# A change to a kernel

A Trainium2 kernel in Tile. Each change is traced through the code before it is run; then its result is given, and at the end why.

## The inputs

From the reference program:

~~~python
D_MODEL = 1024
BATCH = 1
SEQ = 256
DEPTH = 1
SSM_GROUP = 16
SSM_STATE = 64
SSM_WIDTH = D_MODEL // 2
SSM_GROUPS = SSM_WIDTH // SSM_GROUP
HEAD_DIM = 64
N_HEADS = D_MODEL // HEAD_DIM
N_KV = N_HEADS // 4
HPG = N_HEADS // N_KV
ATTN_WIDTH = N_HEADS * HEAD_DIM
KV_WIDTH = N_KV * HEAD_DIM
CMP_BLOCK = 32
CMP_STRIDE = 16
CMP_HIDDEN = 4 * HEAD_DIM
SLC_BLOCK = 64
SLC_TOPK = 16
WINDOW = 512
Q_CHUNK = 64
FORCED_SCORE = 1e4
IN_WIDTH = ATTN_WIDTH + 6 * KV_WIDTH + 3 * N_HEADS + SSM_WIDTH + 2 * D_MODEL
N_GROUPS = 4
EXP_PER_GROUP = 8
N_EXPERTS = N_GROUPS * EXP_PER_GROUP
TOPK_IN_GROUP = 2
D_EXPERT = D_MODEL // 4
MOE_BLOCK = 128
EPS = 1e-6
NEG = -1e30
kernel_name = "hybrid_s5_nsa_hmoe_adaln"
~~~

The reference program's inputs, by name, type and shape:

~~~text
x: float32 [1, 256, 1024]
c: float32 [1, 1024]
ada_w: float32 [1, 1024, 6144]
ada_b: float32 [1, 6144]
norm1_g: float32 [1, 1024]
w_in: float32 [1, 1024, 5168]
ssm_lam_re: float32 [1, 32, 64]
ssm_lam_im: float32 [1, 32, 64]
ssm_log_dt: float32 [1, 32]
ssm_b_re: float32 [1, 32, 64, 16]
ssm_b_im: float32 [1, 32, 64, 16]
ssm_c_re: float32 [1, 32, 16, 64]
ssm_c_im: float32 [1, 32, 16, 64]
ssm_d: float32 [1, 32, 16]
ssm_w_glu: float32 [1, 512, 512]
ssm_w_o: float32 [1, 512, 1024]
nsa_cmp_pos: float32 [1, 2, 32, 64]
nsa_cmp_w1: float32 [1, 2, 2048, 256]
nsa_cmp_w2: float32 [1, 2, 256, 64]
nsa_w_o: float32 [1, 1024, 1024]
w_out: float32 [1, 1024, 1024]
norm2_g: float32 [1, 1024]
moe_w_group: float32 [1, 1024, 4]
moe_b_group: float32 [1, 4]
moe_w_expert: float32 [1, 1024, 32]
moe_b_expert: float32 [1, 32]
moe_w_gate: float32 [1, 32, 1024, 256]
moe_w_up: float32 [1, 32, 1024, 256]
moe_w_down: float32 [1, 32, 256, 1024]
final_g: float32 [1024]
~~~

## The kernel

This version passes the check below. Parts that the changes do not touch are left out, as marked.

~~~python
import math
from contextlib import ExitStack, nullcontext
import concourse.bass as bass
import concourse.tile as tile
from concourse import mybir
from concourse.bass import ds
from concourse._compat import with_exitstack
F32 = mybir.dt.float32
F32R = mybir.dt.float32r
BF16 = mybir.dt.bfloat16
AF = mybir.ActivationFunctionType
ALU = mybir.AluOpType
AX = mybir.AxisListType
PSUM = bass.MemoryType.PSUM
L = 256
D = 1024
EPS = 1e-6
NEG = -1e30
PI = math.pi
MAGIC = 12582912.0
GELU_C = math.sqrt(2.0 / math.pi)
CAP = 64
NE = 32
NW = 4
BLOCKS = [(e, 2, 64) for e in range(0, NW, 2)] + [(e, 4, 32) for e in range(NW, NE, 4)]
GROUPS = [BLOCKS[i:i + 2] for i in range(0, len(BLOCKS), 2)]
NA, NE_, ND, NF, NG = 5, 1, 3, 5, 3
POOL_LO = (("vs", 0), ("vs", 1), ("q1", 0))
_PK = {}
# ... lines 30 to 37 left out
NPK = _n
# ... lines 39 to 41 left out
WIN = ["ks", "kw", "vs", "vw", "q0", "q1", "q2", "q3",
       "ga0", "gs0", "ga1", "gs1", "ga2", "gs2", "ga3", "gs3"]
@with_exitstack
def hybrid(ctx: ExitStack, tc: tile.TileContext, A, out, dbg=None, stop=None):
    nc = tc.nc
    V, S, G, T = nc.vector, nc.scalar, nc.gpsimd, nc.tensor
    if dbg is None:
        def dbg(name, ap):
            return None
    def f32(ap):
        return ap.bitcast(F32)
    cp = ctx.enter_context(tc.tile_pool(name="cp", bufs=1))
    ringA = ctx.enter_context(tc.tile_pool(name="ringA", bufs=NA))
    rings = [ringA]
    turn = [0]
    def set_rings(pools):
        rings[:] = pools
        turn[0] = 0
    def room(name, e, shape, pool=None):
        if pool is None:
            pool = rings[turn[0] % len(rings)]
            turn[0] += 1
        t = pool.tile([128, 2048], F32, name=f"{name}{e}", tag="w")
        n = 1
        for s_ in shape:
            n *= s_
        v = t[:, :n]
        return v.rearrange("p (a b) -> p a b", a=shape[0]) if len(shape) == 2 else v
    def load(src, shape, name, pool=None):
        v = room(name, "", shape, pool)
        nc.sync.dma_start(v, src)
        return v
    prs = ctx.enter_context(ExitStack())
    proj = prs.enter_context(tc.tile_pool(name="proj", bufs=1))
    ssm_stack = ctx.enter_context(ExitStack())
    sp = ssm_stack.enter_context(tc.tile_pool(name="sp", bufs=1, side="right"))
    wps = ctx.enter_context(ExitStack())
    wp = wps.enter_context(tc.tile_pool(name="wp", bufs=1, side="right"))
    prep = ctx.enter_context(ExitStack())
    pp = prep.enter_context(tc.tile_pool(name="pp", bufs=1, side="right"))
    pas, pbs = ctx.enter_context(ExitStack()), ctx.enter_context(ExitStack())
    psa = pas.enter_context(tc.tile_pool(name="psa", bufs=1, space=PSUM, side="right"))
    psb = pbs.enter_context(tc.tile_pool(name="psb", bufs=1, space=PSUM))
    def bank(nm, tag):
        return (psa if tag in ("mm", "o") else psb).tile([128, 512], F32, name=nm, tag=tag, bufs={"mm": 2, "s": 3, "pt": 2, "o": 1}[tag])
    pk = cp.tile([128, NPK1], F32, name="pk")
    x = cp.tile([128, 2, D], F32, name="x")
# ... lines 89 to 92 left out
    pkb = pp.tile([128, 1024], F32, name="pkb")
    win = {}
    def load_win(nm):
        if nm not in win:
            win[nm] = load(A["win"][WIN.index(nm)], [8, 256], f"win_{nm}")
# ... lines 98 to 108 left out
    rb = cp.tile([1, 36], F32, name="rb")
    nc.sync.dma_start(rb, A["rb"])
    def P(name):
        a, b = _PK[name]
        return pk[:, a:b] if b <= NPK1 else pkb[:, a - NPK1:b - NPK1]
    Vc = sp.tile([128, 16, 2, 160], F32, name="Vc")
    V.memset(Vc, 0.0)
    bw = pp.tile([128, 16, 2, 128], F32, name="bw")
    V.memset(bw, 0.0)
    ident = cp.tile([128, 128], F32, name="ident")
    G.memset(ident, 1.0)
    G.affine_select(out=ident, in_=ident, compare_op=ALU.is_equal, fill=0.0, base=0, pattern=[[-1, 128]], channel_multiplier=1)
    identb = cp.tile([128, 128], BF16, name="identb")
    V.tensor_copy(identb, ident)
    I32 = mybir.dt.int32
    itok = pp.tile([128, 128], I32, name="itok", tag="it")
    G.iota(itok, pattern=[[1, 4], [4, 32]], base=0, channel_multiplier=0)
    tk = pp.tile([128, 128], F32, name="tk")
    V.tensor_copy(tk, itok)
    iq = cp.tile([128, 1], I32, name="iq")
    G.iota(iq, pattern=[[0, 1]], base=0, channel_multiplier=4)
    tq = cp.tile([128, 1], F32, name="tq")
# ... lines 131 to 133 left out
    icmp = cp.tile([128, 16], I32, name="icmp")
    G.iota(icmp, pattern=[[16, 16]], base=31, channel_multiplier=0)
    cend = cp.tile([128, 16], F32, name="cend")
    V.tensor_copy(cend, icmp)
    mask0 = cp.tile([128, 272], BF16, name="mask0")
# ... lines 139 to 142 left out
    maskc1 = cp.tile([128, 16], BF16, name="maskc1")
    V.tensor_scalar(cend, cend, -128.0, None, op0=ALU.add)
    V.tensor_scalar(maskc1, cend, tq, NEG, op0=ALU.is_gt, op1=ALU.mult)
    V.memset(maskc1[:, 15:16], NEG)
    rowv = cp.tile([128, 1], F32, name="rowv")
    V.tensor_scalar(rowv, tq, 31.0, None, op0=ALU.is_ge)
    onesb = cp.tile([128, 128], BF16, name="onesb")
    V.memset(onesb, 1.0)
    ltri = cp.tile([128, 128], BF16, name="ltri")
    G.affine_select(out=ltri, in_=onesb, compare_op=ALU.is_gt, fill=0.0, base=0, pattern=[[1, 128]], channel_multiplier=-1)
    it1 = pp.tile([128, 256], I32, name="it1", tag="it")
    G.iota(it1, pattern=[[1, 256]], base=1, channel_multiplier=0)
    itok1 = cp.tile([128, 256], F32, name="itok1")
    V.tensor_copy(itok1, it1)
    desc = cp.tile([128, 8], F32, name="desc")
    V.tensor_scalar(desc, itok1[:, 0:8], -1.0, 9.0, op0=ALU.mult, op1=ALU.add)
    tok1 = cp.tile([128, 2, 2], F32, name="tok1")
    for b in range(2):
        V.tensor_scalar(tok1[:, b], tq.to_broadcast([128, 2]), 128.0 * b + 1.0, None, op0=ALU.add)
    def rsqrt1(o, last, part, pool, nm):
        v_ = pool.tile([128, 1], F32, name=nm + "v")
        h_ = pool.tile([128, 1], F32, name=nm + "h")
        t_ = pool.tile([128, 1], F32, name=nm + "t")
        V.tensor_scalar(v_, last, part, 1.0 / D, op0=ALU.add, op1=ALU.mult)
        V.tensor_scalar(h_, last, part, -0.5 / D, op0=ALU.add, op1=ALU.mult)
        V.tensor_scalar(o.bitcast(I32), v_.bitcast(I32), -0.5, 1597463007.0, op0=ALU.mult, op1=ALU.add)
        for _ in range(3):
            V.scalar_tensor_tensor(t_, o, h_, o, op0=ALU.mult, op1=ALU.mult)
            V.scalar_tensor_tensor(o, t_, 1.5, o, op0=ALU.add, op1=ALU.mult)
    mp = cp
    csb = mp.tile([128, 8, 32], F32, name="csb")
    ct = mp.tile([128, 8], F32, name="ct")
    S.activation(ct, P("c"), AF.Tanh, scale=0.5)
    V.tensor_scalar(ct, ct, 0.5, 0.5, op0=ALU.mult, op1=ALU.add)
    V.tensor_mul(ct, ct, P("c"))
    V.tensor_copy(csb, ct.unsqueeze(2).to_broadcast([128, 8, 32]))
    scr = sp.tile([128, 4480], F32, name="scr")
    xn = scr[:, 0:2048].rearrange("p (b d) -> p b d", b=2)
    xnT = scr[:, 2048:4096].rearrange("p (k t) -> p k t", k=8)
    ss = mp.tile([128, 2], F32, name="ss")
    rstd = mp.tile([128, 2], F32, name="rstd")
# ... lines 184 to 192 left out
    modT = mp.tile([128, 4, 8], F32, name="modT")
    Gm = mp.tile([128, 2, 8], F32, name="Gm")
    def mod_sum(slot, vec, k, tag):
        pm_k = bank(f"pm{vec}{k}", tag)
        for j in range(2):
            for t in range(4):
                T.matmul(pm_k[32 * t:32 * t + 32, 0:256], lhsT=csb[:, 2 * t + j], rhs=slot[:, 2 * t + j], start=j == 0, stop=j == 1, tile_position=(0, 32 * t))
        ms = (pp if vec == 0 else at).tile([128, 256], F32, name=f"msk{vec}{k}", tag=f"msk{vec}", bufs=2 - vec // 2)
        S.copy(ms, pm_k[:, 0:256])
        return pm_k, ms, vec, k
    def mod_end(pm_k, ms, vec, k):
        for v in range(2):
            T.transpose(pm_k[:, 256 + 128 * v:384 + 128 * v], ms[:, 128 * v:128 * v + 128], ident)
        mr = mp.tile([128, 2], F32, name=f"mr{vec}{k}", tag="mr", bufs=2)
        V.tensor_reduce(mr, pm_k[:, 256:512].rearrange("p (v t r) -> p v t r", v=2, t=4)[:, :, :, 0], axis=AX.X, op=ALU.add)
        V.tensor_add(modT[:, vec:vec + 2, k], mr, P("ada_b").rearrange("p (v k) -> p v k", k=8)[:, vec:vec + 2, k])
        V.scalar_tensor_tensor(Gm[:, vec // 2, k:k + 1], modT[:, vec + 1, k:k + 1], 1.0, P("n1g" if vec == 0 else "n2g")[:, k:k + 1], op0=ALU.add, op1=ALU.mult)
    hTh = proj.tile([128, 8, 256], F32R, name="hTh")
    hTl = proj.tile([128, 8, 256], F32R, name="hTl")
    def flat(a_):
        return a_.rearrange("p m t -> p (m t)")
    def split(src, nm, npart=2):
        a, n = src.shape[1], src.shape[2]
        res = []
        st = a // npart
        for i in range(npart):
            s = src[:, i * st:(i + 1) * st]
            hi = proj.tile([128, 1024], F32R, name=f"{nm}h{i}", tag="whi", bufs=2)
            lo = proj.tile([128, 1024], F32R, name=f"{nm}l{i}", tag="wlo", bufs=2)
# ... lines 222 to 226 left out
        return res
    pe_last, mod_due, early, pool_last = [None], [], [True], [None]
    def mm3(o, ah, al, bh, bl, start, stop):
        T.matmul(o, lhsT=ah, rhs=bh, start=start, stop=False)
        T.matmul(o, lhsT=ah, rhs=bl, start=False, stop=False)
        pe_last[0] = T.matmul(o, lhsT=al, rhs=bh, start=False, stop=stop)
    ADA = {"vc": 8, "ks": 9, "kw": 10, "vs": 11, "vw": 12, "ng": 13, "gs1": 14, "gs3": 15,
           "q0": 16, "gs0": 17, "q1": 18, "ga0": 19, "q2": 20, "ga1": 21, "q3": 22, "ga2": 23}
    SUM = {"ga0": 16, "q2": 17, "ga1": 18, "gs2": 19, "ga2": 20, "ga3": 21, "nwo1": 22, "nwo3": 23}
    def tick(nm):
        while mod_due:
            with tc.issue_after(pe_last[0].ins):
                mod_end(*mod_due.pop(0))
        if nm in ADA:
            with tc.issue_after((pool_last if ADA[nm] > 15 else pe_last)[0].ins):
                ada_next(ADA[nm])
        if nm in SUM:
            ada_sum(SUM[nm])
    def mmtile(nm):
        return psa.tile([128, 512], F32, name=nm, tag="mm", bufs=2)
    def proj_T(nm):
        load_win(nm)
        w = split(win[nm], nm)
        o = mmtile(f"pj_{nm}").rearrange("p (m t) -> p m t", m=2)
        for k in range(8):
            for m in range(2):
                c = slice(128 * m, 128 * m + 128)
                mm3(o[:, m], w[k][0][:, c], w[k][1][:, c], hTh[:, k], hTl[:, k], k + m == 0, k + m == 8)
        tick(nm if nm != "q0" else "")
        return o
    def proj_N(nm):
        load_win(nm)
        w = split(win[nm], nm)
        o = mmtile(f"pj_{nm}").rearrange("p (m t) -> p m t", m=2)
        for k in range(8):
            for b in range(2):
                sl = slice(128 * b, 128 * b + 128)
                h_, l_ = hTh[:, k, sl], hTl[:, k, sl]
                mm3(o[:, b], h_, l_, w[k][0], w[k][1], k + b == 0, k + b == 8)
        tick(nm)
        return o
    onesc = cp.tile([128, 128], F32, name="onesc")
    V.memset(onesc, 1.0)
    agr = {}
    def ada_next(sl):
        if sl < 16:
            p_ = mod_sum(load(A["adat"][sl], [8, 256], f"ada_{sl}"), 2, sl - 8, "s")
            if early[0]:
                mod_due.append(p_)
            else:
                mod_end(*p_)
            return
        a_ = agr[sl] = late.tile([128, 256], F32, name=f"agr{sl}", tag="agr", bufs=2)
        for h in range(2):
            w = adt[:, h]
            G.dma_start(w, A["adat"][sl][:, 4 * h:4 * h + 4])
            for t in range(4):
                G.tensor_scalar(w[:, t], w[:, t], ct[:, 4 * h + t:4 * h + t + 1], 1.0, op0=ALU.mult, op1=ALU.mult)
            G.tensor_add(w[:, 0:2], w[:, 0:2], w[:, 2:4])
            if h == 0:
                G.tensor_add(a_, w[:, 0], w[:, 1])
            else:
                G.tensor_add(w[:, 0], w[:, 0], w[:, 1])
                G.tensor_add(a_, a_, w[:, 0])
    def ada_sum(sl):
        with tc.issue_after(pe_last[0].ins):
            g = sl - 16
            pr_ = bank(f"prs{g}", "s")
            g_ = gb[g // 4][:, 256 * (g % 4):256 * (g % 4) + 256]
            T.matmul(pr_[:, 0:256], lhsT=onesc, rhs=agr[sl], start=True, stop=True)
            V.tensor_add(g_, g_, pr_[:, 0:256])
    U = scr[:, 3456:4480].rearrange("p (b g c) -> p b g c", b=2, g=16)
    o4 = [mmtile(f"pj_u{i}").rearrange("p (b n) -> p b n", b=2) for i in range(2)]
    o4 += [bank(f"pj_{nm}", tag).rearrange("p (m t) -> p m t", m=2) for nm, tag in (("kc", "o"), ("vc", "s"))]
    for k in range(8):
        mod_end(*mod_sum(ada1[k], 0, k, "s"))
        hf = pp.tile([128, 256], F32, name=f"hf{k}", tag="hf", bufs=2)
        V.tensor_scalar(hf, xnT[:, k], Gm[:, 0, k:k + 1], modT[:, 0, k:k + 1], op0=ALU.mult, op1=ALU.add)
        S.activation(hTh[:, k], xnT[:, k], AF.Identity, bias=modT[:, 0, k:k + 1], scale=Gm[:, 0, k:k + 1])
        V.tensor_sub(hTl[:, k], hf, f32(hTh[:, k]))
        hi = proj.tile([128, 1024], F32R, name=f"sh{k}", tag="whi", bufs=2)
        lo = proj.tile([128, 1024], F32R, name=f"sl{k}", tag="wlo", bufs=2)
        S.copy(hi, slab[k])
        V.tensor_sub(lo, slab[k], f32(hi))
        for i in range(2):
            for b in range(2):
                sl, c = slice(128 * b, 128 * b + 128), slice(256 * i, 256 * i + 256)
                mm3(o4[i][:, b], hTh[:, k, sl], hTl[:, k, sl], hi[:, c], lo[:, c], k + b == 0, k + b == 8)
        for i in range(2, 4):
            for m in range(2):
# ... lines 317 to 325 left out
    Wt = wp.tile([128, 16, 2, 128], F32, name="Wt")
    Tt = sp.tile([128, 16, 128], F32, name="Tt")
    Vt = Vc[:, :, :, 32:160]
    pows = sp.tile([128, 5, 2, 16], F32, name="pows")
    pwA = sp.tile([128, 8, 2, 16], F32, name="pwA")
    pwB = sp.tile([128, 8, 2, 16], F32, name="pwB")
    aS = sp.tile([128, 3, 2, 2, 16], F32, name="aS")
    def tiny(name):
        return pp.tile([128, 16], F32, name=name)
    dt_ = tiny("dt_")
    lrdt, mag, th, n_, r_, q_, sn, sh_, cs_ = (tiny(n) for n in ("lrdt", "mag", "th", "n_", "r_", "q_", "sn", "sh_", "cs_"))
    ebits = pp.tile([128, 16], mybir.dt.int32, name="ebits")
    def exp_(o, a_):
        V.tensor_scalar(r_, a_, -88.2, 88.2, op0=ALU.max, op1=ALU.min)
        V.tensor_scalar(n_, r_, 1.0 / math.log(2.0), MAGIC, op0=ALU.mult, op1=ALU.add)
        V.tensor_scalar(n_, n_, -MAGIC, None, op0=ALU.add)
        V.scalar_tensor_tensor(r_, n_, -0.693359375, r_, op0=ALU.mult, op1=ALU.add)
        V.scalar_tensor_tensor(r_, n_, 2.12194440e-4, r_, op0=ALU.mult, op1=ALU.add)
        S.activation(q_, r_, AF.Tanh, scale=0.5)
        V.tensor_scalar(ebits, n_, 127.0, 8388608.0, op0=ALU.add, op1=ALU.mult)
        V.tensor_scalar(r_, q_, -1.0, 1.0, op0=ALU.mult, op1=ALU.add)
        V.reciprocal(r_, r_)
        V.scalar_tensor_tensor(r_, q_, 1.0, r_, op0=ALU.add, op1=ALU.mult)
        V.tensor_mul(o, r_, ebits.bitcast(F32))
# ... lines 350 to 360 left out
    V.tensor_scalar(q_, r_, 0.25, None, op0=ALU.mult)
# ... lines 362 to 366 left out
    for a_, b_ in ((1.0 / 120, -1.0 / 720), (-1.0 / 6, 1.0 / 24)):
        V.scalar_tensor_tensor(sn, sn, a_, sh_, op0=ALU.add, op1=ALU.mult)
        V.scalar_tensor_tensor(cs_, cs_, b_, sh_, op0=ALU.add, op1=ALU.mult)
    V.scalar_tensor_tensor(sn, sn, 1.0, q_, op0=ALU.add, op1=ALU.mult)
    V.scalar_tensor_tensor(cs_, cs_, -0.5, sh_, op0=ALU.add, op1=ALU.mult)
    V.tensor_scalar(cs_, cs_, 1.0, None, op0=ALU.add)
    for _ in range(2):
        V.tensor_mul(q_, sn, sn)
        V.scalar_tensor_tensor(sn, sn, 2.0, cs_, op0=ALU.mult, op1=ALU.mult)
# ... lines 376 to 380 left out
    def cmul2(ore, oim, ar, ai, br, bi, t1, t2, t3, t4):
        for e, o_, p_, q_, a_, b_ in ((G, ore, br, bi, t1, t2), (V, oim, bi, br, t3, t4)):
            e.tensor_mul(a_, ar, p_)
            e.tensor_mul(b_, ai, q_)
            (e.tensor_sub if e is G else e.tensor_add)(o_, a_, b_)
    def cmul(eng, ore, oim, ar, ai, br, bi, t1, t2):
        eng.tensor_mul(t1, ar, br)
        eng.tensor_mul(t2, ai, bi)
        eng.tensor_sub(ore, t1, t2)
        eng.tensor_mul(t1, ar, bi)
        eng.tensor_mul(t2, ai, br)
        eng.tensor_add(oim, t1, t2)
# ... lines 393 to 409 left out
    def bc(a):
        return a.unsqueeze(2).to_broadcast([128, 16, 16])
    def h3(a):
        return a.rearrange("p (g h) -> p g h", g=16)
    B0 = pp.tile([128, 16, 2, 32], F32, name="B0")
    G.memset(B0, 0.0)
    bcur = [[pp.tile([128, 16, 16], F32, name=f"b{r}{i}") for r in range(2)] for i in range(2)]
    gw = pp.tile([128, 2, 16, 16], F32, name="gw")
# ... lines 418 to 442 left out
    pk4 = pp.tile([128, 9, 2, 16], F32, name="pk4")
# ... lines 444 to 453 left out
    for i_ in range(3):
        if i_:
            sq, sq_ = pp.tile([128, 2, 16], F32, name=f"sq{i_}"), sq
# ... lines 457 to 461 left out
    sct = sp.tile([128, 2, 16, 8], F32, name="sct")
    sct2 = sp.tile([128, 2, 16, 8], F32, name="sct2")
    R = sp.tile([128, 3, 16, 9], F32, name="R")
# ... lines 465 to 487 left out
    skip = pp.tile([32, 16, 32], F32, name="skip")
    G.tensor_mul(skip, ident[0:32, 0:32].unsqueeze(1).to_broadcast([32, 16, 32]), P("dskip")[0:32].unsqueeze(2).to_broadcast([32, 16, 32]))
    G.memset(Tt, 0.0)
    pst = bank("pst2", "pt").rearrange("p (a b) -> p a b", a=4)
    for gi in range(4):
        for r in range(3):
            for q in range(4):
# ... lines 495 to 497 left out
                else:
                    T.matmul(pst[32 * q:32 * q + 32, gi, 0:32], lhsT=ident[0:32, 0:32], rhs=skip[:, gp], start=False, stop=True, tile_position=(0, 32 * q))
    cws = [load(A["cw1"][n], [8, 256], f"cw1_{n}") for n in range(2)]
    prep.close()
    adar = ctx.enter_context(tc.tile_pool(name="adar", bufs=1))
    adt = adar.tile([128, 2048], F32, name="adt", tag="w").rearrange("p (h t n) -> p h t n", h=2, t=4)
    ringE = ctx.enter_context(tc.tile_pool(name="ringE", bufs=NE_))
    set_rings([ringE] + [ringA] * 5)
# ... lines 506 to 513 left out
    def sc8(a):
        return a.unsqueeze(3).to_broadcast([128, 2, 16, 8])
    sctv = [sp.tile([128, 2, 16, 8], F32, name=f"sctv{i}") for i in range(2)]
    def scan():
        for k in range(1, 8):
            for gh in range(2):
                e, sa, sb, g_ = (G, sct, sct2, slice(0, 10)) if gh == 0 else (V, *sctv, slice(10, 16))
                sa, sb = sa[:, :, g_], sb[:, :, g_]
                if g_.start == g_.stop:
                    continue
                e.tensor_mul(sa, sc8(pwA[:, 1])[:, :, g_], Ls[:, k, 0:2, g_])
                e.tensor_mul(sb, sc8(pwB[:, 1])[:, :, g_], Ls[:, k, 1:3, g_])
                e.tensor_add(sa, sa, sb)
                e.tensor_add(Ls[:, k + 1, 0:2, g_], Ls[:, k + 1, 0:2, g_], sa)
                if k < 7:
                    e.tensor_copy(Ls[:, k + 1, 2, g_], Ls[:, k + 1, 0, g_])
        V.memset(R[:, :, :, 0], 0.0)
        V.tensor_copy(R[:, 0:2, :, 1:8], Ls[:, 8, 0:2, :, 0:7])
# ... lines 532 to 549 left out
    at = ap_.enter_context(tc.tile_pool(name="at", bufs=1))
    cmps = ctx.enter_context(ExitStack())
    cz = cmps.enter_context(tc.tile_pool(name="cz", bufs=1, side="right"))
    KV2 = cz.tile([128, 2, 4, 128], F32, name="KV2")
    for i, nm in enumerate(("kc", "vc")):
# ... lines 555 to 568 left out
    with tc.issue_after(kv_last.ins):
        for q in range(4):
            for jp in range(4):
                S.copy(Tt4[32 * jp:32 * jp + 32, q, :, 32 * jp:128], pst[32 * q:32 * q + 32, :, 0:128 - 32 * jp])
    def gelu2(o, ps_, tmp, tmp2, scale=None):
        S.activation(tmp, ps_, AF.Square)
        V.tensor_scalar(tmp, tmp, 0.044715, 1.0, op0=ALU.mult, op1=ALU.add)
        V.tensor_mul(tmp, tmp, ps_)
        S.activation(tmp2, tmp, AF.Tanh, scale=GELU_C)
        V.scalar_tensor_tensor(o, tmp2, 1.0, ps_, op0=ALU.add, op1=ALU.mult)
    KS = at.tile([128, 4, 528], F32R, name="KS")
    KL = at.tile([128, 4, 528], F32R, name="KL")
    for gp in range(2):
        G.memset(f32(KL[64 - 64 * gp:128 - 64 * gp].rearrange("p (m two) t -> p m two t", two=2)[:, :, gp]), 0.0)
    def keys(nm, offs):
        o = proj_T(nm)
        for gp in range(2):
            own = slice(64 * gp, 64 * gp + 64)
            for b in range(2):
                src = o[own, :, 128 * b:128 * b + 128]
                for hv in range(2):
                    hs = slice(64 * hv, 64 * hv + 64)
                    dst = KS[hs].rearrange("p (m two) t -> p m two t", two=2)[:, :, gp, offs[b]:offs[b] + 128]
                    (S.copy if hv == gp else V.tensor_copy)(dst, src)
                V.tensor_sub(KL[own].rearrange("p (m two) t -> p m two t", two=2)[:, :, gp, offs[b]:offs[b] + 128], src,
                             f32(KS[own].rearrange("p (m two) t -> p m two t", two=2)[:, :, gp, offs[b]:offs[b] + 128]))
    keys("ks", (128, 0))
    pc = psb.tile([128, 512], F32, name="pc", tag="pt", bufs=2)
    for n in range(4):
        if n > 1:
            cws.append(load(A["cw1"][n], [8, 256], f"cw1_{n}"))
        cw = cws[n]
        tick(f"cw{n}")
        blk = cz.tile([128, 2, 4, 4, 16], F32, name=f"blk{n}", tag="blk", bufs=2)
        G.memset(blk[:, :, :, :, 15:16].rearrange("p k c g o -> p k c (g o)"), 0.0)
        for kd in range(2):
            k8 = KV2[:, kd].rearrange("p g (m e) -> p e g m", e=8)
            V.tensor_tensor(blk[:, kd, :, :, 0:15], k8[:, 4 * (n % 2):4 * (n % 2) + 4, :, n // 2:n // 2 + 15],
                            P("pos")[:, 16 * kd + 4 * n:16 * kd + 4 * n + 4].unsqueeze(2).unsqueeze(3).to_broadcast([128, 4, 4, 15]), op=ALU.add)
        for c in range(4):
            for kd in range(2):
                T.matmul(pc[64 * kd:64 * kd + 64, 0:256], lhsT=blk[:, kd, c].rearrange("p g n -> p (g n)"), rhs=cw[:, 4 * kd + c],
                         start=n + c == 0, stop=n + c == 6, tile_position=(0, 64 * kd))
    ch = cz.tile([128, 256], F32, name="ch")
    ca = cz.tile([128, 256], F32, name="ca")
    cb = cz.tile([128, 256], F32, name="cb")
    gelu2(ch, pc[:, 0:256], ca, cb)
    pch = psb.tile([128, 512], F32, name="pch", tag="pt", bufs=2)
    for m in range(2):
        T.transpose(pch[:, 128 * m:128 * m + 128], ch[:, 128 * m:128 * m + 128], ident)
    hid = cz.tile([128, 2, 128], F32, name="hid")
    S.activation(hid, pch[:, 0:256], AF.Copy, scale=0.5)
    pkc = psb.tile([128, 512], F32, name="pkc", tag="pt", bufs=2)
    w2k = P("w2k").rearrange("p (m d) -> p m d", m=2)
# ... lines 623 to 631 left out
    vcn = at.tile([64, 64], F32, name="vcn")
    S.copy(vcn, pkc[0:64, 64:128])
    vcz = at.tile([64, 2, 4, 64], F32, name="vcz")
    bm = at.tile([64, 4], F32, name="bm")
    V.tensor_reduce(bm, ident[0:64, 0:64].rearrange("p (h n) -> p h n", n=16), axis=AX.X, op=ALU.add)
    rep = at.tile([64, 2, 2, 2, 16], F32, name="rep")
    for g2_ in range(2):
        for ii in range(2):
            V.tensor_copy(rep[:, g2_, ii].rearrange("p g n -> p (g n)"), ident[0:64, 32 * g2_:32 * g2_ + 32])
    pvr = psb.tile([128, 512], F32, name="pvr", tag="pt", bufs=2)
    for g2_ in range(2):
# ... lines 643 to 650 left out
    vv = at.tile([128, 2, 2, 256], F32, name="vv")
    for i, nm in enumerate(("vs", "vw")):
# ... lines 653 to 660 left out
    ogs = at.tile([48, 256], F32, name="ogs")
# ... lines 662 to 664 left out
    gt = at.tile([128, 2, 48], F32, name="gt")
    V.tensor_copy(gt, og[:, 256:384].rearrange("p (b c) -> p b c", b=2)[:, :, 0:48])
    V.tensor_scalar(gt, gt, 0.5, 0.5, op0=ALU.mult, op1=ALU.add)
    dbg("gt", gt)
    dbg("KS", f32(KS))
    stp = ap_.enter_context(tc.tile_pool(name="stp", bufs=1))
    sys_ = ctx.enter_context(ExitStack())
    sy = sys_.enter_context(tc.tile_pool(name="sy", bufs=1, side="right"))
    yTh = stp.tile([128, 4, 256], F32R, name="yTh")
    yTl = stp.tile([128, 4, 256], F32R, name="yTl")
    y_last = [None]
    def outputs(o, hb, tl):
        for jj in range(4):
            for m in range(3):
                for q in range(4):
                    gp = 8 * hb + 4 * tl + q
                    dst = o[32 * q:32 * q + 32, tl].rearrange("p (b j c) -> p j b c", b=2, j=4)[:, jj]
                    if m == 0:
                        lw, rw = Tt[:, gp, 32 * jj:32 * jj + 32], U[:, :, gp]
                    else:
                        lw, rw = Vt[:, gp, m - 1, 32 * jj:32 * jj + 32], Ls[:, 0:8, m - 1, gp].rearrange("p k s -> p s k")
                    y_last[0] = T.matmul(dst, lhsT=lw, rhs=rw, start=m == 0, stop=m == 2, tile_position=(0, 32 * q))
    for hb in range(2):
        o = bank(f"y{hb}", "s").rearrange("p (m t) -> p m t", m=2)
        for tl in range(2):
            outputs(o, hb, tl)
        of = o.rearrange("p m t -> p (m t)")
        ya = sy.tile([128, 512], F32, name=f"ya{hb}", tag="ya")
        yb = sy.tile([128, 512], F32, name=f"yb{hb}", tag="yb")
        gelu2(ya, of, ya, yb)
        S.activation(flat(yTh[:, 2 * hb:2 * hb + 2]), ya, AF.Copy, scale=0.5)
        V.scalar_tensor_tensor(flat(yTl[:, 2 * hb:2 * hb + 2]), ya, 0.5, f32(flat(yTh[:, 2 * hb:2 * hb + 2])), op0=ALU.mult, op1=ALU.subtract)
    with tc.issue_after(y_last[0].ins):
        q0 = proj_T("q0")
    early[0] = False
    sys_.close()
    ssm_stack.close()
    gbp = ctx.enter_context(tc.tile_pool(name="gbp", bufs=1, side="right"))
    gb = [gbp.tile([128, 1024], F32, name=f"gb{i}") for i in range(2)]
    for i, vec in enumerate((2, 5)):
        nc.sync.dma_start(gb[i], A["ada_b"][:, 1024 * vec:1024 * vec + 1024].to_broadcast([128, 1024]))
    lats = ctx.enter_context(ExitStack())
    late = lats.enter_context(tc.tile_pool(name="late", bufs=1, side="right"))
    oTh = late.tile([128, 8, 256], F32R, name="oTh")
    oTl = late.tile([128, 8, 256], F32R, name="oTl")
    ats = ctx.enter_context(ExitStack())
    aw = ats.enter_context(tc.tile_pool(name="aw", bufs=1, side="right"))
    def glu():
        wg_ = load(A["glu"], [4, 512], "glu")
        zs = []
        for mh in range(2):
            wg = split(wg_[:, :, 256 * mh:256 * mh + 256], f"glu{mh}", 1)
            zs.append(mmtile(f"z{mh}").rearrange("p (m t) -> p m t", m=2))
            for k in range(4):
                for m in range(2):
                    c = slice(128 * m, 128 * m + 128)
                    mm3(zs[mh][:, m], wg[k][0][:, c], wg[k][1][:, c], yTh[:, k], yTl[:, k], k + m == 0, k + m == 4)
        for mh in range(2):
            h_, l_ = flat(yTh[:, 2 * mh:2 * mh + 2]), flat(yTl[:, 2 * mh:2 * mh + 2])
            za = aw.tile([128, 768], F32, name=f"za{mh}", tag="pr", bufs=2)[:, 0:512]
            zb = aw.tile([128, 768], F32, name=f"zb{mh}", tag="pr", bufs=2)[:, 0:512]
# ... lines 726 to 731 left out
    def gate(nm):
        o = proj_T(nm)
        tg[nm] = late.tile([128, 512], F32, name=f"t_{nm}")
        S.activation(tg[nm], flat(o), AF.Tanh, scale=0.5)
    def ssm_out(n):
        gate(f"gs{n}")
        t = tg[f"gs{n}"]
        w = split(load(A["wso"][n], [4, 256], f"wso{n}"), f"wso{n}", 1)
        o = mmtile(f"p2_{n}").rearrange("p (m t) -> p m t", m=2)
        for k in range(4):
            for m in range(2):
                c = slice(128 * m, 128 * m + 128)
                mm3(o[:, m], w[k][0][:, c], w[k][1][:, c], yTh[:, k], yTl[:, k], k + m == 0, k + m == 4)
        V.scalar_tensor_tensor(t, t, 1.0, flat(o), op0=ALU.add, op1=ALU.mult)
    FILL = ((lambda: ssm_out(0),), (lambda: gate("ga0"), lambda: ssm_out(1)), (lambda: gate("ga1"), lambda: ssm_out(2)),
            (lambda: gate("ga2"), lambda: gate("ga3"), lambda: ssm_out(3)))
    for qc in range(4):
        G2_, ip = qc // 2, qc % 2
        o = proj_T(f"q{qc}") if qc else q0
        QS = aw.tile([128, 2, 2, 256], F32R, name=f"QS{qc}", tag="QS", bufs=2)
# ... lines 752 to 758 left out
        SC = aw.tile([128, 2, 4, 16], F32, name=f"SC{qc}", tag="SC", bufs=2)
        po = psa.tile([128, 2, 256], F32, name=f"po{qc}", tag="o", bufs=1)
        pTs = [None, None]
        for ii in range(2):
            for gp in range(2):
# ... lines 764 to 767 left out
                s0 = psb.tile([128, 512], F32, name=f"s0{nm}", tag="s", bufs=3)
                s1 = psb.tile([128, 512], F32, name=f"s1{nm}", tag="s", bufs=3)
                s2 = psb.tile([128, 512], F32, name=f"s2{nm}", tag="s", bufs=3)
                def score(s_, t0, c0, n, masks):
                    T.matmul(s_[:, 0:n], lhsT=QS[:, ii, gp, t0:t0 + 128], rhs=KS[:, g, c0:c0 + n], start=True, stop=False)
                    T.matmul(s_[:, 0:n], lhsT=QS[:, ii, gp, t0:t0 + 128], rhs=KL[:, g, c0:c0 + n], start=False, stop=False)
                    for z, (a_, b_, m_) in enumerate(masks):
                        T.matmul(s_[:, a_:b_], lhsT=identb, rhs=m_, start=False, stop=z == len(masks) - 1)
# ... lines 776 to 778 left out
                st = aw.tile([128, 4, 4], F32, name=f"st{nm}", tag="st", bufs=4)
# ... lines 780 to 785 left out
                pr = aw.tile([128, 768], F32, name=f"pr{nm}", tag="pr", bufs=2)
# ... lines 787 to 794 left out
                pta = psb.tile([128, 512], F32, name=f"pta{nm}", tag="pt", bufs=2)
                ptb = psb.tile([128, 512], F32, name=f"ptb{nm}", tag="pt", bufs=2)
# ... lines 797 to 800 left out
                pT = aw.tile([128, 768], F32, name=f"pT{nm}", tag="pT", bufs=2)
# ... lines 802 to 810 left out
        cst = aw.tile([128, 2, 4], F32, name=f"cst{qc}", tag="cst", bufs=2)
        cst2 = aw.tile([128, 2, 4], F32, name=f"cst2{qc}", tag="cst2", bufs=2)
        V.tensor_reduce(cst, SC, axis=AX.X, op=ALU.max)
        V.tensor_tensor(SC, SC, cst.unsqueeze(3).to_broadcast([128, 2, 4, 16]), op=ALU.subtract)
        S.activation(SC, SC, AF.Exp, scale=0.125)
        V.tensor_reduce(cst, SC, axis=AX.X, op=ALU.add)
# ... lines 817 to 821 left out
        V.tensor_tensor(SC, SC, cst2.unsqueeze(3).to_broadcast([128, 2, 4, 16]), op=ALU.mult)
        ptc = psb.tile([128, 512], F32, name=f"ptc{qc}", tag="pt", bufs=2)
        for b in range(2):
            T.transpose(ptc[0:64, 128 * b:128 * b + 128], SC[:, b].rearrange("p h n -> p (h n)"), ident)
        pTc = aw.tile([64, 256], F32, name=f"pTc{qc}", tag="pTc", bufs=2)
# ... lines 827 to 841 left out
    ringD = ctx.enter_context(tc.tile_pool(name="ringD", bufs=ND))
# ... lines 843 to 845 left out
    mg = mgs.enter_context(tc.tile_pool(name="mg", bufs=1))
    perm = mg.tile([128, 128], F32, name="perm")
    V.tensor_scalar(perm, itok1[:, 0:128], tq, 1.0, op0=ALU.subtract, op1=ALU.is_equal)
    G2, sh2 = Gm[:, 1], modT[:, 2]
    g1b, g2b = gb
    wr = P("wr").rearrange("p (k e) -> p k e", k=8)
    wrs = mp.tile([128, 8, 36], F32, name="wrs")
    V.tensor_tensor(wrs, wr, G2.unsqueeze(2).to_broadcast([128, 8, 36]), op=ALU.mult)
    mgh = mg.tile([128, 8, 256], F32R, name="mgh")
    mgl = mg.tile([128, 8, 256], F32R, name="mgl")
    for m4 in range(4):
        ta, ts_ = tg[f"ga{m4}"], tg[f"gs{m4}"]
        w1s = split(nwo[m4], f"nwo{m4}")
        o1 = psb.tile([128, 2, 256], F32, name=f"p1_{m4}", tag="s", bufs=3)
# ... lines 860 to 864 left out
        V.scalar_tensor_tensor(ta, ta, 1.0, flat(o1), op0=ALU.add, op1=ALU.mult)
# ... lines 866 to 869 left out
    prb = psa.tile([128, 512], F32, name="prb", tag="mm", bufs=2)
    for k in range(8):
        T.matmul(prb[0:1, 0:36], lhsT=sh2[:, k:k + 1], rhs=wr[:, k], start=k == 0, stop=k == 7)
    V.tensor_add(rb, rb, prb[0:1, 0:36])
    T.matmul(prb[:, 0:36], lhsT=onesc[0:1], rhs=rb, start=True, stop=True)
    rbias = mp.tile([128, 36], F32, name="rbias")
    S.copy(rbias, prb[:, 0:36])
    lats.close()
    ringF = ctx.enter_context(tc.tile_pool(name="ringF", bufs=NF, side="right"))
    pbs.close()
    pm_ = ctx.enter_context(tc.tile_pool(name="pm_", bufs=1, space=PSUM))
    ss2 = mp.tile([128, 2, 4], F32, name="ss2")
    plg = psa.tile([128, 2, 36], F32, name="plg", tag="o", bufs=1)
    px_due, pl_due = [], []
    def x2_T(n, b, xT):
        px = pm_.tile([128, 2, 128], F32, name=f"px{n}{b}", tag=f"acc{n % 2}{b}")
        for m in range(2):
            T.transpose(px[:, m], x[:, b, 256 * n + 128 * m:256 * n + 128 * m + 128], ident)
        S.copy(xT[:, :, 128 * b:128 * b + 128], px)
        pl_due.append((n, b, xT))
    def x2_logits(n, b, xT):
        for m in range(2):
            pe_last[0] = T.matmul(plg[:, b], lhsT=xT[:, m, 128 * b:128 * b + 128], rhs=wrs[:, 2 * n + m], start=n + m + b == 0, stop=n + m + b == 5)
    for n in range(4):
        wo = split(wout[n], f"wout{n}")
        cs = slice(256 * n, 256 * n + 256)
        tmp = mg.tile([128, 2, 256], F32, name=f"x2t{n}", tag="x2t", bufs=1)
        xT = mg.tile([128, 2, 256], F32, name=f"xT{n}", tag="xT", bufs=2)
# ... lines 898 to 914 left out
    acc = [[pm_.tile([128, 512], F32, name=f"acc{b}{h}", tag=f"acc{b}{h}") for h in range(2)] for b in range(2)]
# ... lines 916 to 923 left out
    rp = rq.enter_context(tc.tile_pool(name="rp", bufs=1, side="right"))
    mo = cp
    low8 = wr.rearrange("p k e -> p (k e)")[:, 0:64].rearrange("p (i j) -> p i j", i=8)
    V.tensor_tensor(low8, desc.unsqueeze(1).to_broadcast([128, 8, 8]), desc.unsqueeze(2).to_broadcast([128, 8, 8]), op=ALU.is_gt)
    rstd2 = rp.tile([128, 2], F32, name="rstd2")
    part = rp.tile([128, 2], F32, name="part")
# ... lines 930 to 934 left out
    lg = rp.tile([128, 2, 36], F32, name="lg")
# ... lines 936 to 938 left out
    pmr = ctx.enter_context(tc.tile_pool(name="pmr", bufs=1, space=PSUM, side="right"))
# ... lines 940 to 948 left out
    def rt_(name, shape):
        return rp.tile([128, 2] + shape, F32, name=name)
    def bc3(a_, n):
        return a_.unsqueeze(2).to_broadcast([128, 2, n])
    def rank(vals, n, nm):
        cmp_ = csb.rearrange("p a b -> p (a b)")[:, 0:4 * n * n].rearrange("p (b i z j) -> p b i z j", b=2, i=n, z=2)
        r_ = rt_("rank" + nm, [n])
        one, oth = vals.unsqueeze(3).to_broadcast([128, 2, n, n]), vals.unsqueeze(2).to_broadcast([128, 2, n, n])
        V.tensor_tensor(cmp_[:, :, :, 1], one, oth, op=ALU.is_equal)
        V.tensor_tensor(cmp_[:, :, :, 0], one, oth, op=ALU.is_lt)
        V.tensor_tensor(cmp_[:, :, :, 1], cmp_[:, :, :, 1], low8[:, 0:n, 0:n].unsqueeze(1).to_broadcast([128, 2, n, n]), op=ALU.mult)
        V.tensor_reduce(r_, cmp_.rearrange("p b i z j -> p b i (z j)"), axis=AX.X, op=ALU.add)
        return r_
    gl = lg[:, :, 0:4]
    grank, goh, em, el = rank(gl, 4, "g"), rt_("goh", [4]), rt_("em", [4, 8]), rt_("el", [8])
    V.tensor_scalar(goh, grank, 0.5, None, op0=ALU.is_lt)
# ... lines 965 to 968 left out
    V.tensor_scalar(sel, erank, 1.5, None, op0=ALU.is_lt)
    rw = mo.tile([128, 2, 2, 32], F32, name="rw")
    rk1, wsel = rw[:, 0], rw[:, 1]
    mselb = rp.tile([128, 2, 32], BF16, name="mselb")
    for m_ in (mselb, msel):
        V.tensor_tensor(m_.rearrange("p b (g e) -> p b g e", g=4), sel.unsqueeze(2).to_broadcast([128, 2, 4, 8]), gob, op=ALU.mult)
    prk = pmr.tile([128, 512], F32, name="prk", tag="dn1")[:, 0:96].rearrange("p (a e) -> p a e", a=3)
# ... lines 976 to 982 left out
    yh, ot, yl, O2 = (proj.tile([128, 1024], F32R, name=f"room{i_}", tag=("whi", "wlo")[i_ // 2], bufs=2).rearrange("p (h d) -> p h d", h=2) for i_ in range(4))
# ... lines 984 to 987 left out
    def masks(gi):
        e0, _, s_ = GROUPS[gi][0]
        n = sum(n_e for _, n_e, _ in GROUPS[gi])
        O4 = O2[:, gi % 2, 0:2 * n * s_].rearrange("p (b e s) -> p b e s", b=2, e=n)
        for b in range(2):
            dve_last[0] = V.tensor_tensor(O4[:, b], rk1[:, b, e0:e0 + n].unsqueeze(2).to_broadcast([128, n, s_]), itok1[:, CAP - s_:CAP].unsqueeze(1).to_broadcast([128, n, s_]), op=ALU.is_equal)
        return O4.rearrange("p b e s -> p b (e s)")
    own = mo.tile([128, 3, 8], F32, name="own")
# ... lines 996 to 1000 left out
    mgs.close()
    mx = ctx.enter_context(ExitStack())
    mw = mx.enter_context(tc.tile_pool(name="mw", bufs=2))
    t2 = pk[:, 0:512].rearrange("p (h d) -> p h d", h=2)
    ringG = mx.enter_context(tc.tile_pool(name="ringG", bufs=NG))
    rest = rings[turn[0] % 6:] + rings[:turn[0] % 6]
    set_rings([adar] + rest[:4] + [ringD] + [ringF] * NF + [ringD] * 2 + rest[4:] + [ringG] * NG)
    def gather(O, S_, nm):
        xe = []
        for kp in range(4):
            pg = pmr.tile([128, 2, 256], F32, name=f"pg{nm}{kp}", tag="pg")
            xk = xe4[:, 2 * kp:2 * kp + 2]
            for ki in range(2):
                k = 2 * kp + ki
                for b in range(2):
                    for i, h in enumerate((hh_, hl_)):
                        T.matmul(pg[:, ki, 0:S_], lhsT=h[:, b, 128 * k:128 * k + 128], rhs=O[:, b], start=b + i == 0, stop=b + i == 2)
            for ki in range(2):
                k = 2 * kp + ki
                if ki:
                    S.activation(xk[:, ki, 0:S_], pg[:, ki, 0:S_], AF.Identity, bias=sh2[:, k:k + 1], scale=G2[:, k:k + 1])
                else:
                    dve_last[0] = V.tensor_scalar(xk[:, ki, 0:S_], pg[:, ki, 0:S_], G2[:, k:k + 1], sh2[:, k:k + 1], op0=ALU.mult, op1=ALU.add)
            xe += [xk[:, 0], xk[:, 1]]
            if kp == 1:
                dve_half[0] = dve_last[0]
        return xe
    def slots(M, O, mts, nm):
        pmeta = pmr.tile([128, 512], F32, name=f"pmeta{nm}", tag="pg")
        res = []
        for i, (mt, mine) in enumerate(mts):
# ... lines 1032 to 1034 left out
            ws = mw.tile([128, 2], F32, name=f"ws{nm}{i}", tag="ws", bufs=4)
            wt = mw.tile([128, 8], F32, name=f"wt{nm}{i}", tag="wt")
# ... lines 1037 to 1041 left out
    def ffn_block(n_e, s_, xe, ws, wgu, wdn, nm, last):
        M = s_ * n_e
        gu = pmr.tile([128, 512], F32, name=f"gu{nm}", tag="gu")
# ... lines 1045 to 1051 left out
        OT = OT2[:, count[0] % 2]
# ... lines 1053 to 1058 left out
        pa_ = pmr.tile([128, 512], F32, name=f"pa{nm}", tag="dn1")[:, 0:256].rearrange("p (c t) -> p c t", c=2)
        for c in range(2):
            T.transpose(pa_[:, c, 0:M], t[0:M, 128 * c:128 * c + 128], ident[0:M, 0:M])
        ac = mw.tile([128, 2, 128], F32, name=f"ac{nm}", tag="ac")
        S.activation(ac[:, :, 0:M], pa_[:, :, 0:M], AF.Copy, scale=0.5)
        for h in range(2):
            dn = (pmr if h else pm_).tile([128, 512], F32, name=f"dn{nm}{h}", tag=f"dn{h}")
# ... lines 1066 to 1075 left out
        def sums():
            for h in range(2):
                for b in range(2):
                    sl = slice(128 * b, 128 * b + 128)
                    T.matmul(acc[b][h], lhsT=OT[0:M, sl], rhs=yh[0:M, h], start=False, stop=False)
                for b in range(2):
                    sl = slice(128 * b, 128 * b + 128)
                    T.matmul(acc[b][h], lhsT=OT[0:M, sl], rhs=yl[0:M, h], start=False, stop=last)
# ... lines 1084 to 1087 left out
    def weights():
        gm, gtmp, gsum, m1, m2 = rt_("gm", []), rt_("gtmp", [4]), rt_("gsum", []), rt_("m1", []), rt_("m2", [])
        o1, o2, etmp = rt_("o1", [8]), rt_("o2", [8]), rt_("etmp", [8])
        V.tensor_reduce(gm, gl, axis=AX.X, op=ALU.max)
        V.tensor_tensor(gtmp, gl, bc3(gm, 4), op=ALU.subtract)
        S.activation(gtmp, gtmp, AF.Exp)
        V.tensor_scalar(o1, erank, 0.5, None, op0=ALU.is_lt)
        V.tensor_sub(o2, sel, o1)
        V.tensor_reduce(m1, el, axis=AX.X, op=ALU.max)
        V.tensor_tensor(etmp, o2, el, op=ALU.mult)
        V.tensor_reduce(m2, etmp, axis=AX.X, op=ALU.add)
        V.tensor_sub(m2, m2, m1)
        S.activation(m2, m2, AF.Exp)
        V.tensor_reduce(gsum, gtmp, axis=AX.X, op=ALU.add)
        V.reciprocal(gsum, gsum)
        V.tensor_scalar(m1, m2, 1.0, None, op0=ALU.add)
# ... lines 1104 to 1106 left out
        V.tensor_tensor(o1, o1, bc3(m1, 8), op=ALU.mult)
        V.tensor_tensor(o2, o2, bc3(m2, 8), op=ALU.mult)
        V.tensor_add(o1, o1, o2)
        V.tensor_tensor(wsel.rearrange("p b (g e) -> p b g e", g=4), o1.unsqueeze(2).to_broadcast([128, 2, 4, 8]), gob, op=ALU.mult)
        meta = mo.tile([128, 2, 8, 10], F32R, name="meta")
# ... lines 1112 to 1119 left out
        cnt = mo.tile([128, 32], I32, name="cnt")
        last_ = rp.tile([128, 32], F32, name="last_")
# ... lines 1122 to 1124 left out
        cmx = mo.tile([128, 1], I32, name="cmx")
        V.tensor_reduce(cmx, last_, axis=AX.X, op=ALU.max)
# ... lines 1127 to 1156 left out
    ss3 = mo.tile([128, 2, 2], F32, name="ss3")
    rstd3 = mo.tile([128, 2], F32, name="rstd3")
    part3 = mo.tile([128, 2], F32, name="part3")
    def squares():
        for h in range(2):
            for b in range(2):
                S.activation(ty2[:, b], acc[b][h], AF.Square, accum_out=ss3[:, b, h:h + 1])
            if h == 0:
                V.tensor_scalar(part3, ss3[:, :, 0], D * EPS, None, op0=ALU.add)
# ... lines 1166 to 1168 left out
    with tc.If(cmax > CAP):
        with tc.For_i(0, NE) as e:
            ce = nc.values_load(cnt[0:1, ds(e, 1)], min_val=0, max_val=256 + CAP - 32)
            for blk_ in range(1, 256 // CAP + 1):
                with tc.If(ce > CAP * blk_):
# ... lines 1174 to 1176 left out
                    rc = mw.tile([128, 2, 2, 1], F32, name=f"rc{nm}", tag="rc")
                    V.tensor_copy(rc, rw[:, :, :, ds(e, 1)])
                    V.tensor_scalar(rc[:, 0], rc[:, 0], -float(CAP * blk_), None, op0=ALU.add)
                    gm_ = mw.tile([128, 2, 10], F32R, name=f"gm{nm}", tag="gm")
# ... lines 1181 to 1184 left out
                    O = O2[:, 0, 0:128].rearrange("p (b s) -> p b s", b=2)
# ... lines 1186 to 1197 left out
        c, a_ = slice(c0, c0 + n), acc[b][c0 // 512][:, c0 % 512:c0 % 512 + n]
# ... lines 1199 to 1205 left out
def _lay(i):
    import numpy as np
    def kp(a):
        return a.reshape(-1, 128).T
# ... lines 1210 to 1220 left out
    pk["dskip"] = np.tile(i["ssm_d"][0].reshape(16, 32).T, (4, 1))
# ... lines 1222 to 1231 left out
    for n, nm in enumerate(("kc", "vc", "ks", "vs", "kw", "vw")):
# ... lines 1233 to 1258 left out
def kernel(**inputs):
# ... lines 1260 to 1265 left out
    arrays, A = {}, {}
    for name, a in _lay({n: _np.asarray(v) for n, v in inputs.items()}).items():
        arrays[f"in_{name}_dram"] = a
        A[name] = nc.dram_tensor(f"in_{name}_dram", a.shape, _mybir.dt.from_np(a.dtype), kind="ExternalInput").ap()
    out = nc.dram_tensor("out_0_dram", (1, L, D), F32, kind="ExternalOutput").ap()
# ... lines 1271 to 1275 left out
~~~

## The check

Each version is built for the chip and then run in the instruction-level simulator with its race detector on. The run must end, and the outputs must be finite and agree with the reference within bounds. A version can fail by a data race, a semaphore race, a deadlock, NaN or inf, wrong values, a read of memory that it has not written, or a refusal by the build. The simulator fills memory that was never written with NaN and refuses most reads of bytes that still belong to an earlier tile. Tile gives a tile its slot at its first write; tiles of one tag take their slots in the order in which the code first writes them, while other ready work may be reordered; a deadlock over slots is found when the kernel is built. The race detector takes semaphore waits and drains, with what follows from them, as order. Queue order serves between TensorE's matmuls and transposes, except in the row-tile case below; on another engine it does not order a compute instruction's write after an earlier compute instruction's read, whatever the distance. It also counts as data races, when nothing orders them, two engines on one PSUM bank and 32-partition quadrant, reads included; two matmuls from different row tiles of one tiling mode into one bank and quadrant; and two Pool instructions in which different Q7 cores both read or both write the same 16 partitions, the cores being counted from each operand's start partition. A wait on an engine's compute instruction covers its earlier compute instructions. Most reads of SBUF or PSUM bytes last written under another tensor's name are refused, padding included.

## Change 1, to the kernel above

~~~diff
--- before.py
+++ after.py
@@ -230,18 +230,15 @@
         T.matmul(o, lhsT=ah, rhs=bh, start=start, stop=False)
         T.matmul(o, lhsT=ah, rhs=bl, start=False, stop=False)
         pe_last[0] = T.matmul(o, lhsT=al, rhs=bh, start=False, stop=stop)
-    ADA = {"vc": 8, "ks": 9, "kw": 10, "vs": 11, "vw": 12, "ng": 13, "gs1": 14, "gs3": 15,
-           "q0": 16, "gs0": 17, "q1": 18, "ga0": 19, "q2": 20, "ga1": 21, "q3": 22, "ga2": 23}
-    SUM = {"ga0": 16, "q2": 17, "ga1": 18, "gs2": 19, "ga2": 20, "ga3": 21, "nwo1": 22, "nwo3": 23}
+    ADA = {"vc": (8,), "ks": (16, 9), "kw": (17, 10), "vs": (18, 11), "vw": (19, 12), "ng": (20, 13), "q0": (21,), "gs0": (22,), "q1": (23,),
+           "gs1": (14,), "gs3": (15,)}
     def tick(nm):
         while mod_due:
             with tc.issue_after(pe_last[0].ins):
                 mod_end(*mod_due.pop(0))
-        if nm in ADA:
-            with tc.issue_after((pool_last if ADA[nm] > 15 else pe_last)[0].ins):
-                ada_next(ADA[nm])
-        if nm in SUM:
-            ada_sum(SUM[nm])
+        for sl in ADA.get(nm, ()):
+            with tc.issue_after(pe_last[0].ins):
+                (ada_gate if sl > 15 else ada_next)(sl)
     def mmtile(nm):
         return psa.tile([128, 512], F32, name=nm, tag="mm", bufs=2)
     def proj_T(nm):
@@ -265,36 +262,22 @@
                 mm3(o[:, b], h_, l_, w[k][0], w[k][1], k + b == 0, k + b == 8)
         tick(nm)
         return o
-    onesc = cp.tile([128, 128], F32, name="onesc")
-    V.memset(onesc, 1.0)
-    agr = {}
+    quart = cp.tile([128, 128], F32, name="quart")
+    V.memset(quart, 0.0)
+    for t in range(4):
+        V.memset(quart[32 * t:32 * t + 1], 1.0)
     def ada_next(sl):
-        if sl < 16:
-            p_ = mod_sum(load(A["adat"][sl], [8, 256], f"ada_{sl}"), 2, sl - 8, "s")
-            if early[0]:
-                mod_due.append(p_)
-            else:
-                mod_end(*p_)
-            return
-        a_ = agr[sl] = late.tile([128, 256], F32, name=f"agr{sl}", tag="agr", bufs=2)
-        for h in range(2):
-            w = adt[:, h]
-            G.dma_start(w, A["adat"][sl][:, 4 * h:4 * h + 4])
-            for t in range(4):
-                G.tensor_scalar(w[:, t], w[:, t], ct[:, 4 * h + t:4 * h + t + 1], 1.0, op0=ALU.mult, op1=ALU.mult)
-            G.tensor_add(w[:, 0:2], w[:, 0:2], w[:, 2:4])
-            if h == 0:
-                G.tensor_add(a_, w[:, 0], w[:, 1])
-            else:
-                G.tensor_add(w[:, 0], w[:, 0], w[:, 1])
-                G.tensor_add(a_, a_, w[:, 0])
-    def ada_sum(sl):
-        with tc.issue_after(pe_last[0].ins):
-            g = sl - 16
-            pr_ = bank(f"prs{g}", "s")
-            g_ = gb[g // 4][:, 256 * (g % 4):256 * (g % 4) + 256]
-            T.matmul(pr_[:, 0:256], lhsT=onesc, rhs=agr[sl], start=True, stop=True)
-            V.tensor_add(g_, g_, pr_[:, 0:256])
+        p_ = mod_sum(load(A["adat"][sl], [8, 256], f"ada_{sl}"), 2, sl - 8, "s")
+        if early[0]:
+            mod_due.append(p_)
+        else:
+            mod_end(*p_)
+    def ada_gate(sl):
+        g = sl - 16
+        pm_g, ms, _, _ = mod_sum(load(A["adat"][sl], [8, 256], f"ada_{sl}"), 2, sl - 8, "s")
+        g_ = gb[g // 4][:, 256 * (g % 4):256 * (g % 4) + 256]
+        pe_last[0] = T.matmul(pm_g[:, 256:512], lhsT=quart, rhs=ms, start=True, stop=True)
+        V.tensor_add(g_, g_, pm_g[:, 256:512])
     U = scr[:, 3456:4480].rearrange("p (b g c) -> p b g c", b=2, g=16)
     o4 = [mmtile(f"pj_u{i}").rearrange("p (b n) -> p b n", b=2) for i in range(2)]
     o4 += [bank(f"pj_{nm}", tag).rearrange("p (m t) -> p m t", m=2) for nm, tag in (("kc", "o"), ("vc", "s"))]
@@ -500,9 +483,12 @@
     cws = [load(A["cw1"][n], [8, 256], f"cw1_{n}") for n in range(2)]
     prep.close()
     adar = ctx.enter_context(tc.tile_pool(name="adar", bufs=1))
-    adt = adar.tile([128, 2048], F32, name="adt", tag="w").rearrange("p (h t n) -> p h t n", h=2, t=4)
     ringE = ctx.enter_context(tc.tile_pool(name="ringE", bufs=NE_))
-    set_rings([ringE] + [ringA] * 5)
+    set_rings([adar, ringE] + [ringA] * 5)
+    gbp = ctx.enter_context(tc.tile_pool(name="gbp", bufs=1))
+    gb = [gbp.tile([128, 1024], F32, name=f"gb{i}") for i in range(2)]
+    for i, vec in enumerate((2, 5)):
+        nc.sync.dma_start(gb[i], A["ada_b"][:, 1024 * vec:1024 * vec + 1024].to_broadcast([128, 1024]))
     dbg("Wt", Wt)
     dbg("Tt", Tt)
     dbg("Vt", Vt)
@@ -609,13 +595,12 @@
             for kd in range(2):
                 T.matmul(pc[64 * kd:64 * kd + 64, 0:256], lhsT=blk[:, kd, c].rearrange("p g n -> p (g n)"), rhs=cw[:, 4 * kd + c],
                          start=n + c == 0, stop=n + c == 6, tile_position=(0, 64 * kd))
-    ch = cz.tile([128, 256], F32, name="ch")
     ca = cz.tile([128, 256], F32, name="ca")
     cb = cz.tile([128, 256], F32, name="cb")
-    gelu2(ch, pc[:, 0:256], ca, cb)
+    gelu2(ca, pc[:, 0:256], ca, cb)
     pch = psb.tile([128, 512], F32, name="pch", tag="pt", bufs=2)
     for m in range(2):
-        T.transpose(pch[:, 128 * m:128 * m + 128], ch[:, 128 * m:128 * m + 128], ident)
+        T.transpose(pch[:, 128 * m:128 * m + 128], ca[:, 128 * m:128 * m + 128], ident)
     hid = cz.tile([128, 2, 128], F32, name="hid")
     S.activation(hid, pch[:, 0:256], AF.Copy, scale=0.5)
     pkc = psb.tile([128, 512], F32, name="pkc", tag="pt", bufs=2)
@@ -699,10 +684,6 @@
     early[0] = False
     sys_.close()
     ssm_stack.close()
-    gbp = ctx.enter_context(tc.tile_pool(name="gbp", bufs=1, side="right"))
-    gb = [gbp.tile([128, 1024], F32, name=f"gb{i}") for i in range(2)]
-    for i, vec in enumerate((2, 5)):
-        nc.sync.dma_start(gb[i], A["ada_b"][:, 1024 * vec:1024 * vec + 1024].to_broadcast([128, 1024]))
     lats = ctx.enter_context(ExitStack())
     late = lats.enter_context(tc.tile_pool(name="late", bufs=1, side="right"))
     oTh = late.tile([128, 8, 256], F32R, name="oTh")
@@ -871,7 +852,7 @@
     for k in range(8):
         T.matmul(prb[0:1, 0:36], lhsT=sh2[:, k:k + 1], rhs=wr[:, k], start=k == 0, stop=k == 7)
     V.tensor_add(rb, rb, prb[0:1, 0:36])
-    T.matmul(prb[:, 0:36], lhsT=onesc[0:1], rhs=rb, start=True, stop=True)
+    T.matmul(prb[:, 0:36], lhsT=quart[0:1], rhs=rb, start=True, stop=True)
     rbias = mp.tile([128, 36], F32, name="rbias")
     S.copy(rbias, prb[:, 0:36])
     lats.close()
@@ -1003,8 +984,8 @@
     mw = mx.enter_context(tc.tile_pool(name="mw", bufs=2))
     t2 = pk[:, 0:512].rearrange("p (h d) -> p h d", h=2)
     ringG = mx.enter_context(tc.tile_pool(name="ringG", bufs=NG))
-    rest = rings[turn[0] % 6:] + rings[:turn[0] % 6]
-    set_rings([adar] + rest[:4] + [ringD] + [ringF] * NF + [ringD] * 2 + rest[4:] + [ringG] * NG)
+    rest = rings[turn[0] % 7:] + rings[:turn[0] % 7]
+    set_rings(rest[:5] + [ringD] + [ringF] * NF + [ringD] * 2 + rest[5:] + [ringG] * NG)
     def gather(O, S_, nm):
         xe = []
         for kp in range(4):
~~~

### Trace

1. Hunks, in order.
 - `ADA` maps a name to a tuple of slices; gates 16 to 23 move to ks, kw, vs, vw, ng, q0, gs0, q1; `SUM` goes; `tick` loops.
 - `onesc` becomes `quart`; the Pool arithmetic and `ada_sum` go; `ada_gate` uses `mod_sum` (bank tag "s", ms tag "msk2"), one matmul and one add into `gb`.
 - `adt` goes; pool `adar` (tag "w") joins the rings at the front; `gbp` opens here on the left.
 - `ch` goes; `ca` is both scratch and output of `gelu2`.
 - The old `gbp` block goes.
 - `rbias` takes `quart[0:1]`.
 - The ring list for the experts is rebuilt with modulus 7.

2. Arithmetic of the gate. `mod_sum` runs, for t = 0..3 and j = 0..1, lhsT=`csb[:, 2t+j]` ([128, 32], every column ct[:, 2t+j]) against `slot[:, 2t+j]` ([128, 256]). Rows 32t to 32t+31 of `pm_k[:, 0:256]` each hold the sum over partitions for k = 2t and 2t+1. `S.copy(ms, pm_k[:, 0:256])` takes all 128 rows, and all four quadrants were written, so nothing undefined enters. `quart` is 0 except rows 0, 32, 64, 96, so the product is ms[0]+ms[32]+ms[64]+ms[96] on all 128 output rows. That is the sum over p and k of ct times adat, as the old Pool products followed by `onesc` gave. The index `g = sl - 16` into `gb[g // 4]` is unchanged: 16 goes to gb[0] columns 0:256, 19 to gb[0] 768:1024, 23 to gb[1] 768:1024.

3. Does the second matmul harm the first half of the bank? Its `start=True` clears written-bits across the whole 2 KiB bank in four quadrants, but not data, and the first half accumulates no more. The matmul reads `ms`, so it comes after the ScalarE read of the same bank. `V.tensor_add(g_, g_, pm_g[:, 256:512])` reads what the matmul wrote. No two engines can be in that bank at once. The four column tiles share one row tile and are in separate quadrants; the Trainium skill's PSUM page confines a `first_mm` clear to the quadrants written, so t = 1 does not clear t = 0.

4. Operands: `quart` and `ms` are fp32 in SBUF; the output is 256 fp32 columns at byte 1024 of one bank. The add has one PSUM input. The memsets `quart[32 * t:32 * t + 1]` start at partitions 0, 32, 64, 96 and follow the full memset as tracked overlapping writes. Legal.

5. Is "msk2", with bufs = 2 - 2 // 2 = 1, a slot deadlock? At vc: ms8 is written and pushed to `mod_due`. At ks: `while mod_due` first emits the transposes of ms8, then gate 16 writes ms16 and its matmul reads it, then slice 9 writes ms9 and pushes. At kw: the end of 9 precedes gate 17. At ng: the end of 12, gate 20, then 13; the `tick("")` of q0 ends 13. Every last reader is emitted before the next tile's first write. With `early` False, slices 14 and 15 end at once. No cycle.

6. Do edges of `issue_after` make one? `pe_last[0]` is read on entering each block, and inside it `ada_gate` sets it to its own matmul. The following `ada_next(9)` block therefore hangs on that matmul, earlier in code. All edges point backwards.

7. Bank tag "s", three slots. At ks: pm8 ends, pm16 is self-contained, pm9 stays. At ng: pm20 is self-contained and pm13 stays until q0, while y0 and y1 take the other two; that holding of pm13 existed before. At gs0 and q1 in the attention loop the new bank needs only its own copy, matmul and add, like slice 14 at gs1, and nothing later must run first to free s0..s2. The exact place of the FILL calls is left out, but `ssm_out(1)` already took an "s" bank from that place.

8. Are all eight gates run? ks, kw, vs, vw, ng each had an ADA entry. `proj_T` suppresses the tick of q0, so `tick("q0")` must stand in left-out code: the old version needed `agr[16]`, created only by it, for "ga0". gs0 comes through `gate`, q1 through `proj_T`. All precede `g1b, g2b = gb`. That unseen tick needs `at` for ms and `psb`; slices 14 and 15 still use both later, so both are open.

9. `gb` before its first use: the broadcast DMA is issued straight after `gbp` opens, before the ks tick. The tracked write then read, `gb[i]` to `V.tensor_add`, gets a semaphore wait. Its storage may be reused from an earlier pool, but it is written in full (1024 columns each) before any read. `gbp` sits on the left above ringE, neither of which the printed lines close, and the `ap_` pools open above it, so stack order holds.

10. Rings. `set_rings([adar, ringE] + [ringA] * 5)` gives seven turns for 1+1+5 slots. `adar` bufs=1 gets one tile per seven loads. Gate loads add eight, each consumed in the tick that emits it. `cws[0]` and `cws[1]` hold two ringA slots until after ks, leaving three; vc takes turn 0 or so, ks and slices 16, 9 follow. Even if more were preloaded in left-out lines, the load order follows use apart from `cws[0]` and `cws[1]`. Expert list: before 1+4+1+5+2+2+3 = 18, now 5+1+5+2+2+3 = 18, with `rest` rotated from the oldest of seven. Slot counts agree.

11. `gelu2(ca, pc, ca, cb)`: Square, scale, multiply into ca; Tanh to cb; the last op reads cb and PSUM and writes ca. ca's old value is dead and its read by Tanh precedes through cb. The transposes read the new ca.

12. `quart[0:1]` is row 0, all ones, as `onesc[0:1]` was. rbias is unchanged.

13. Space. From the close of `pp` to the close of `sp`, `gb` adds 8 KiB, and `ch` returns 1 KiB only while `cz` is open. Visible then, in KiB: ringA 40, proj 32, adar 8, ringE 8, gbp 8, sp about 54.6 (Vc 20, scr 17.5, Tt 8, rest about 9), at about 26, cz about 11. That is about 188 plus `cp`, where x is 8 and the others perhaps 9. The result is near 205 of about 208, but NPK1 and several tiles are left out, so the total cannot be formed. Later phases do not grow: gb only changes side and `agr` leaves 2 KiB. This stays an open risk of a refusal, not a finding.

14. Removed waits: those of the Pool chain on `adt` and `agr` go with their buffers. `late` has no reader of them left. Hidden users of `onesc` or `adt` cannot be seen.

15. Weighing: no fault follows from printed lines. The riskiest new access is the matmul into the second half of the bank that ScalarE reads, closed by `rhs=ms`. The main doubt is SBUF space during the compression phase. The forecast is a pass, with a refusal for space as the next likeliest result.

Verdict before the run: it passes the check (chance of passing: 80 in 100).

### Result

The version passed the check. It also gave the right result on a Trainium2 chip.

## Why change 1 passed

A near version deadlocked:

~~~text
DeadlockException: Deadlock detected!
Tile wng_1754 (needed by I-1755, InstDMACopy from kernel.py::72) is waiting for a slot of tag 'w' of pool 'ringE' (bufs=1); all of that tag's slots are held by ada_17_1538.
Tile msk28_1226 (needed by I-1227, InstTensorCopy from kernel.py::201) is waiting for a slot of tag 'msk2' of pool 'at' (bufs=1); all of that tag's slots are held by msk21_1213.
Tile pm29_1540 (needed by I-1541, InstMatmult from kernel.py::199) is waiting for a slot of tag 's' of pool 'psb' (bufs=3); all of that tag's slots are held by pm21_1204, pm22_1527, pm28_1217.
[cut]
~~~

From that version to this one:

~~~diff
--- before.py
+++ after.py
@@ -231,5 +231,5 @@
         T.matmul(o, lhsT=ah, rhs=bl, start=False, stop=False)
         pe_last[0] = T.matmul(o, lhsT=al, rhs=bh, start=False, stop=stop)
-    ADA = {"vc": (8,), "ks": (9, 16), "kw": (10, 17), "vs": (11, 18), "vw": (12, 19), "ng": (13, 20), "q0": (21,), "gs0": (22,), "q1": (23,),
+    ADA = {"vc": (8,), "ks": (16, 9), "kw": (17, 10), "vs": (18, 11), "vw": (19, 12), "ng": (20, 13), "q0": (21,), "gs0": (22,), "q1": (23,),
            "gs1": (14,), "gs3": (15,)}
     def tick(nm):
~~~

The riskiest place is tag `msk2`, which has one slot (`bufs=2 - vec // 2`). `ada_next` leaves its ms in `mod_due` for a later tick, while `ada_gate` needs the same slot and reads its ms at once. `"ks": (16, 9)` keeps this right. The tick first ends slice 8, then gate 16 writes and reads its ms, and only then does slice 9 take the slot.

The near version has `(9, 16)`. Slice 9 (`msk21`) sits in `mod_due`, and gate 16 (`msk28`) waits for its slot, as the second line of the message says. The reader of `msk21` is emitted at the next tick. The printed one is `tick("cw0")`, under `tc.issue_after(pe_last[0].ins)`. By then `ada_gate` has set `pe_last[0]` to its own matmul, which reads `msk28`. So the reader is likely held behind the instruction that waits for its slot.

The other two lines follow: `pm29` (gate 17) lacks a bank because `pm21`, `pm28` and `pm22` hold all three, and `wng` waits for the ring slot of `ada_17`. In the passing order the same backward edge is harmless, since the gate's matmul needs nothing from slice 9. The rule comes from the code and the message: a one-slot tile must have its last reader able to issue before the next tile's first write.

The trace in hindsight. Step 5 decided it: "Every last reader is emitted before the next tile's first write", the property that the near version loses. Step 6 is sound but names only the edge into `ada_next(9)`. It leaves out the one from the gate's matmul to `mod_end`, first met at `tick("cw0")`, which likely closes the near version's cycle.

Steps 7, 8, 10 and 13 rest partly on left-out lines: where FILL is called, the hidden `tick("q0")`, the ring position, and the size of `cp`. Step 13's sum also omits `Wt` (4096 fp32, 16 KiB), whose pool closes in no printed line. The pass settles that space suffices and that those slots do not deadlock. The separate chip run gave the right result.

To carry over. When immediate and deferred users share a one-slot tag in one tick, check that the deferred tile is written last, and that no `issue_after` edge puts its reader behind an instruction waiting for that slot.
